# A change to a kernel

A Trainium2 kernel in raw Bass. Each change is traced through the code before it is run; then its result is given, and at the end why.

## The inputs

From the reference program:

~~~python
D_MODEL = 1024
BATCH = 1
SEQ = 256
DEPTH = 2
DEC_BATCH = 8
DEC_SEQ = 1
PAST_LEN = 2048
PAGE_SIZE = 128
N_META = 16
EPS = 1e-6
N_EVEN = (DEPTH + 1) // 2
N_ODD = DEPTH // 2
D_POOL = D_MODEL // 2
POOL_WINDOWS = (2, 4, 8, 16)
N_POOL_GROUPS = len(POOL_WINDOWS)
POOL_GROUP = D_POOL // N_POOL_GROUPS
POOL_BUF = max(POOL_WINDOWS) - 1
D_SSM = D_MODEL - D_POOL
SSM_GROUP = 16
N_SSM_GROUPS = D_SSM // SSM_GROUP
SSM_STATE = 64
D_FF = 2816
GLA_HEADS = 4
GLA_DK = D_MODEL // 2 // GLA_HEADS
GLA_DV = D_MODEL // GLA_HEADS
GLA_KEY = GLA_HEADS * GLA_DK
GLA_VAL = GLA_HEADS * GLA_DV
GLA_GATE_RANK = 16
GLA_GATE_NORM = 16.0
GLA_CHUNK = 64
META_PAD = (-N_META) % GLA_CHUNK
N_EXPERTS = 8
TOP_K = 2
D_EXPERT = 896
kernel_name = "hybrid_pool_s5_gla_moe_step"
~~~

The reference program's inputs, by name, type and shape:

~~~text
x_prompt: float32 [1, 256, 1024]
x_sample: float32 [8, 1, 1024]
state_pool: float32 [1, 8, 15, 512]
state_s5_re: float32 [1, 8, 32, 64]
state_s5_im: float32 [1, 8, 32, 64]
state_gla: float32 [1, 8, 4, 128, 256]
meta_tokens: float32 [16, 1024]
norm_mix_e: float32 [1, 1024]
w_in_e: float32 [1, 1024, 1024]
w_pool: float32 [1, 4, 128, 128]
pool_scale: float32 [1, 512]
s5_a_re: float32 [1, 32, 64]
s5_a_im: float32 [1, 32, 64]
s5_log_dt: float32 [1, 32]
s5_b_re: float32 [1, 32, 64, 16]
s5_b_im: float32 [1, 32, 64, 16]
s5_c_re: float32 [1, 32, 16, 64]
s5_c_im: float32 [1, 32, 16, 64]
s5_d: float32 [1, 512]
w_glu: float32 [1, 512, 512]
b_glu: float32 [1, 512]
w_out_e: float32 [1, 1024, 1024]
norm_ffn_e: float32 [1, 1024]
ffn_w1: float32 [1, 1024, 2816]
ffn_w3: float32 [1, 1024, 2816]
ffn_w2: float32 [1, 2816, 1024]
norm_mix_o: float32 [1, 1024]
w_in_o: float32 [1, 1024, 3072]
w_gk1: float32 [1, 1024, 16]
w_gk2: float32 [1, 16, 512]
b_gk: float32 [1, 512]
gla_norm: float32 [1, 256]
w_out_o: float32 [1, 1024, 1024]
norm_ffn_o: float32 [1, 1024]
w_router: float32 [1, 1024, 8]
moe_w1: float32 [1, 8, 1024, 896]
moe_w3: float32 [1, 8, 1024, 896]
moe_w2: float32 [1, 8, 896, 1024]
norm_final: float32 [1024]
~~~

## The kernel

This version passes the check below. Parts that the changes do not touch are left out, as marked.

~~~python
import math
import concourse.bass as bass
from concourse import mybir
from contextlib import ExitStack
F32 = mybir.dt.float32
U32 = mybir.dt.uint32
ALU = mybir.AluOpType
ACT = mybir.ActivationFunctionType
AX = mybir.AxisListType
P = 128
D = 1024
DC = D // P
NPROMPT = 272
NSAMP = 8
T = NPROMPT + NSAMP
# ... lines 16 to 18 left out
ST = 16
FF = 2816
FC = FF // P
H = 4
DV = 256
VC = DV // P
CH = 68
NCH = NPROMPT // CH
SUB = 17
NSUB = CH // SUB
# ... lines 29 to 36 stand in the diff
W_IN_E, W_GLU, W_OUT_E = 0, 4, 5
FFN_UP = W_OUT_E + 4
FFN_DOWN = FFN_UP + FC
# ... lines 40 to 55 stand in the diff
PI_3 = TWO_PI - PI_1 - PI_2
ROUND = 12582912.0
def build(nc, xT_d, vecs_d, cst_d, sel_d, s5p_d, h0_d, bblk_d, cblk_d, past_d, wpool_d, main_d,
          up_d, down_d, gk1_d, gk2_d, router_d, sgla_d,
          yT_d, poolp_d, pools_d, s5p_out, s5s_out, glap_d, glas_d):
    ctx = ExitStack()
    with ctx:
        def sb(name, shape, dt=F32):
            return ctx.enter_context(nc.sbuf_tensor(name, shape, dt))
        def sem(name):
            return ctx.enter_context(nc.semaphore(name))
        ring = sb("ring", [P, SLOTS, UNIT])
        xT = sb("xT", [P, DC, T])
        xn = sb("xn", [P, DC, T])
# ... lines 70 to 72 left out
        cst = sb("cst", [P, NCST])
        ident = cst[:, C_ID:C_ID + P]
        ones = cst[:, C_ONE:C_ONE + P]
        W = 22400
        work = sb("work", [P, W])
        at = [0]
        def region(*shape, rows=P):
            n = int(math.prod(shape))
            v = work[0:rows, at[0]:at[0] + n]
            at[0] += n
            assert at[0] <= W, at[0]
            if len(shape) == 2:
                v = v.rearrange("p (a b) -> p a b", a=shape[0])
            if len(shape) == 3:
                v = v.rearrange("p (a b c) -> p a b c", a=shape[0], b=shape[1])
            return v
# ... lines 89 to 93 left out
        at[0] = dyn
# ... lines 95 to 115 left out
        at[0] = 0
        hF = region(FC, T)
        silF = region(3, T)
        at[0] = 0
# ... lines 120 to 135 left out
        S = region(H, DV)
# ... lines 137 to 147 left out
        assert at[0] <= W - 560 - DC * NE, at[0]
        at[0] = W - 560 - DC * NE
        assert at[0] >= 0
        router = region(DC, NE)
        oT = xn
        vtok = [sq[0:CH, 0:4, :].rearrange("p a b -> p (a b)")[:, 0:H * DV],
# ... lines 154 to 169 stand in the diff
        units_used = sem("units_used")
        x_loaded, s5_loaded, late_loaded = sem("x_loaded"), sem("s5_loaded"), sem("late_loaded")
        cst_loaded = sem("cst_loaded")
        l1_loaded = sem("l1_loaded")
        sel_loaded = sem("sel_loaded")
        x_ready = sem("x_ready")
        sq_ready, ss_ready, std_ready, xn_ready = (sem(n) for n in ("sq_ready", "ss_ready", "std_ready", "xn_ready"))
        dve_link, act_link, pool_link = sem("dve_link"), sem("act_link"), sem("pool_link")
        dense_done = sem("dense_done")
        u_copied = sem("u_copied")
        s5_dt, s5_arg, s5_trig, s5_tab = sem("s5_dt"), sem("s5_arg"), sem("s5_trig"), sem("s5_tab")
        bu_done, bu_rot = sem("bu_done"), sem("bu_rot")
        scan_done, back_done, y_done, y_out = sem("scan_done"), sem("back_done"), sem("y_done"), sem("y_out")
        hs_ready, ys_done = sem("hs_ready"), sem("ys_done")
        d_ready, pool_out = sem("d_ready"), sem("pool_out")
# ... lines 185 to 191 stand in the diff
        q_copied = sem("q_copied")
        dec_arg, dec_exp, dec_ready = sem("dec_arg"), sem("dec_exp"), sem("dec_ready")
        zero_att = sem("zero_att")
        vtr_done, vtr_copied, ktr_done, ktr_copied = (sem(n) for n in ("vtr_done", "vtr_copied", "ktr_done", "ktr_copied"))
        att_done, att_copied, o_done, o_copied, kv_done, S_ready = (
            sem(n) for n in ("att_done", "att_copied", "o_done", "o_copied", "kv_done", "S_ready"))
        str_done, str_copied, samp_loaded0, samp_loaded1 = (
            sem(n) for n in ("str_done", "str_copied", "samp_loaded0", "samp_loaded1"))
        samp_loaded = [samp_loaded0, samp_loaded1]
        samp_saved = [sem("samp_saved0"), sem("samp_saved1")]
# ... lines 202 to 210 stand in the diff
                return dense_done, 2 * (n + 1)
            if n == W_GLU:
                return dense_done, DENSE_GLU + 4
            if n < FFN_UP:
                return dense_done, DENSE_OUT + 2 * (n - W_OUT_E + 1)
            if n < FFN_DOWN:
                return up_done, n - FFN_UP + 1
            if n < W_IN_O:
                return dense_done, DENSE_DOWN + -(-UT * (n - FFN_DOWN + 1) // FC)
            if n < W_OUT_O:
                return dense_done, DENSE_IN_O + 2 * (n - W_IN_O + 1)
            return dense_done, DENSE_OUT_O + 2 * (n - W_OUT_O + 1)
        def back(i, length):
            return 3 if i >= 3 else i + length - max(x for x in range(length) if x % 3 == i)
        def bc(ap, shape):
            return ap.broadcast_to(shape)
        def tokens(ap, h=None):
            return ap[:, :, 0:NPROMPT]
        block = ctx.enter_context(nc.Block())
        @block.sync
        def _(sp):
            for n in range(MOE):
# ... lines 233 to 257 stand in the diff
                pool.wait_ge(scan_done, j + 1)
                if j >= 2:
                    pool.wait_ge(y_done, j - 1)
                g = scanned[:, j % 2]
                nc.gpsimd.tensor_tensor(backC[:, j % 2], g, bc(cosT[:, j:j + 1, :], [P, 2, NPROMPT]), ALU.mult)
                nc.gpsimd.tensor_tensor(backS[:, j % 2], g, bc(sinT[:, j:j + 1, :], [P, 2, NPROMPT]),
                                        ALU.mult).then_inc(back_done, 1)
            pool.wait_ge(s5_states, 1)
            pool.dma_start(s5p_out, glast).then_inc(states_out, 16)
            pool.wait_ge(hs_ready, 1)
            pool.dma_start(s5s_out, hS).then_inc(states_out, 16)
# ... lines 269 to 278 left out
            pool.dma_start(glap_d, S).then_inc(states_out, 16)
            pool.wait_ge(states_out, 3 * 16)
        @block.scalar
        def _(act):
            links = [0]
            def link(ins):
                links[0] += 1
                ins.then_inc(act_link, 1)
                act.wait_ge(act_link, links[0])
            act.dma_start(xT[:, :, :], xT_d).then_inc(x_loaded, 16)
            act.dma_start(cst[:, :], cst_d).then_inc(cst_loaded, 16)
# ... lines 290 to 296 left out
            def squares(i, k):
                if i:
                    act.wait_ge(x_ready, 8 * (i - 1) + k + 1)
                nc.scalar.activation(sq[:, k, :], xT[:, k, :], ACT.Square).then_inc(sq_ready, 1)
            def std(i):
                act.wait_ge(ss_ready, i + 1)
                nc.scalar.activation(rstd[:, :], pairs[2][:, 1, 0:T], ACT.Sqrt, scale=1.0 / D,
                                     bias=cst[:, C_EPS:C_EPS + 1]).then_inc(std_ready, 1)
            act.wait_ge(s5_loaded, 16)
            nc.scalar.activation(par[:, 0], s5p[:, 2], ACT.Exp).then_inc(s5_dt, 1)
# ... lines 307 to 315 left out
            def copy_u(o):
                act.wait_ge(dense_done, o + 1)
                if o < 4:
                    nc.scalar.copy(ycat[:, 4 + o, :], banks[o % 2][:, 0:T]).then_inc(u_copied, 1)
                else:
# ... lines 321 to 323 left out
                    nc.scalar.copy(pbuf[:, g, :, PAST], banks[o % 2][:, NPROMPT:T]).then_inc(u_copied, 1)
            copy_u(0)
            copy_u(1)
            for j in range(ST):
# ... lines 328 to 333 left out
                if 8 <= j < 12:
                    g = j - 8
                    act.wait_ge(dense_done, 9 + g)
# ... lines 337 to 341 left out
            for m in range(4):
                act.wait_ge(dense_done, 13 + m)
                if m >= 2:
                    act.wait_ge(gated, m - 1)
# ... lines 346 to 350 left out
            act.wait_ge(states_out, 2 * 16)
            act.dma_start(gk1, gk1_d).then_inc(l1_loaded, 16)
            act.dma_start(gk2, gk2_d).then_inc(l1_loaded, 16)
            act.dma_start(router, router_d).then_inc(l1_loaded, 16)
            with act.Fori(0, 2) as r:
                for i in range(SLOTS):
                    act.wait_ge(up_done, SLOTS * r + (i + 1))
                    act.wait_ge(gated, SLOTS * r + (GATED0 + i - back(i, SLOTS) + 1))
                    nc.scalar.activation(silF[:, i % 3, :], pairs[i % 3][:, 0, 0:T], ACT.Silu).then_inc(sil_done, 1)
# ... lines 360 to 363 left out
            nc.scalar.copy(low, pairs[2][0:16, 0, 0:T]).then_inc(low_copied, 1)
# ... lines 365 to 373 left out
            for o in range(16):
                act.wait_ge(dense_done, DB + o + 1)
                b = banks[(DB + o) % 2][:, 0:T]
                if o < 4:
                    nc.scalar.mul(qT[:, o, :], b, float(P) ** -0.5).then_inc(q_copied, 1)
                elif o < 8:
                    nc.scalar.copy(kT[:, o - 4, :], b).then_inc(q_copied, 1)
                else:
                    nc.scalar.copy(vT[:, o - 8, :], b).then_inc(q_copied, 1)
            for n, t in enumerate([qd] + kd):
                act.wait_ge(dec_arg, n + 1)
                nc.scalar.activation(t, t, ACT.Exp).then_inc(dec_exp, 1)
            nc.scalar.activation(qe, bT, ACT.Exp).then_inc(dec_exp, 1)
            act.wait_ge(dec_arg, 6)
            nc.scalar.activation(ke, ke, ACT.Exp).then_inc(dec_exp, 1)
            act.wait_ge(dec_arg, 7)
            nc.scalar.activation(elast, elast, ACT.Exp).then_inc(dec_exp, 1)
            nc.scalar.activation(egS, gx[:, :, NPROMPT:T], ACT.Exp).then_inc(dec_exp, 1)
            for o in range(16, 24):
                act.wait_ge(dense_done, DB + o + 1)
                nc.scalar.activation(gS[:, o - 16, :], banks[(DB + o) % 2][:, 0:T], ACT.Silu).then_inc(q_copied, 1)
# ... lines 395 to 408 left out
            nc.scalar.copy(ktokS, pairs[0][0:NSAMP, 0, :]).then_inc(str_copied, 1)
            nc.scalar.copy(vtokS[:, 0:512], pairs[0][0:NSAMP, 1, :]).then_inc(str_copied, 1)
            nc.scalar.copy(vtokS[:, 512:1024], pairs[1][0:NSAMP, 0, :]).then_inc(str_copied, 1)
# ... lines 412 to 415 left out
            for p in range(NSAMP // 2):
                act.wait_ge(samp_ready, H * (p + 1))
                act.dma_start(glas_d[:, 2 * p:2 * p + 2], samp[p % 2]).then_inc(samp_saved[p % 2], 16)
                if p + 2 < NSAMP // 2:
                    act.wait_ge(so_done, p + 1)
                    act.wait_ge(samp_saved[p % 2], 16)
                    load_pair(p + 2)
            act.wait_ge(so_done, NSAMP // 2)
            nc.scalar.copy(oT[:, :, NPROMPT:T],
                           pairs[1][:, 1, 0:DC * NSAMP].rearrange("p (b a) -> p a b", a=DC)).then_inc(so_copied, 1)
# ... lines 426 to 428 left out
                nc.scalar.activation(sq[:, k, :], oT[:, k, :], ACT.Square).then_inc(osq_ready, 1)
            for h in range(H):
                act.wait_ge(oss_done, h + 1)
                nc.scalar.activation(rms[:, h, :], pairs[h % 2][:, 0, 0:T], ACT.Sqrt, scale=1.0 / DV,
                                     bias=cst[:, C_EPS:C_EPS + 1]).then_inc(ostd_ready, 1)
# ... lines 434 to 452 stand in the diff
            std(4)
            for k in range(DC):
                act.wait_ge(xn_ready, 8 * 4 + k + 1)
                act.dma_start(yT_d[:, k, :], xn[:, k, :]).then_inc(y_saved, 16)
            for s in (0, 1):
                act.wait_ge(samp_saved[s], 16 * NSAMP // 4)
# ... lines 459 to 461 left out
        def _(dve):
            links = [0]
            def link(ins):
                links[0] += 1
                ins.then_inc(dve_link, 1)
                dve.wait_ge(dve_link, links[0])
# ... lines 468 to 476 left out
            def residual(first):
                for m in range(DC):
                    dve.wait_ge(dense_done, first + m + 1)
                    v.tensor_tensor(xT[:, m, :], xT[:, m, :], banks[m % 2][:, 0:T], ALU.add).then_inc(x_ready, 1)
# ... lines 481 to 493 left out
            v.tensor_scalar(carg, t1, -1.0, math.pi / 2, ALU.mult, ALU.add).then_inc(s5_arg, 1)
# ... lines 495 to 548 left out
            v.tensor_scalar(cf[:, 2], w0, -1.0, None, ALU.mult).then_inc(s5_folded, 1)
# ... lines 550 to 570 left out
            def skip(c):
# ... lines 572 to 574 left out
                v.scalar_tensor_tensor(z[:, c, 0:NPROMPT], ycat[:, 4 + c, 0:NPROMPT], vecs[:, V_D + c:V_D + c + 1],
                                       pairs[2][:, c % 2, 0:NPROMPT], ALU.mult, ALU.add).then_inc(yp_out, 1)
            for j in range(ST):
                dve.wait_ge(bu_done, j + 1)
                src = pairs[j % 2][:, :, 0:NPROMPT]
                v.tensor_copy(buS[:, :, j, :], pairs[j % 2][:, :, NPROMPT:T])
                v.tensor_tensor(rotA, src, bc(cosT[:, j:j + 1, :], [P, 2, NPROMPT]), ALU.mult)
                ins = v.tensor_tensor(rotB, src, bc(sinT[:, j:j + 1, :], [P, 2, NPROMPT]), ALU.mult)
# ... lines 583 to 599 left out
            shp = [P, ST, NSAMP]
# ... lines 601 to 633 left out
            for m in range(4):
                dve.wait_ge(sig_ready, m + 1)
                v.tensor_tensor(ycat[:, 4 + m, :], z[:, m, :], sig[:, m % 2, :], ALU.mult).then_inc(gated, 1)
            residual(DENSE_OUT)
            normalize(1)
            with dve.Fori(0, 2) as r:
                for i in range(SLOTS):
                    dve.wait_ge(sil_done, SLOTS * r + (i + 1))
                    v.tensor_tensor(hF[:, bass.ds(SLOTS * r + i, 1), :].rearrange("p a b -> p (a b)"),
                                    silF[:, i % 3, :], pairs[i % 3][:, 1, 0:T], ALU.mult).then_inc(gated, 1)
# ... lines 644 to 656 left out
            v.tensor_tensor(qd.rearrange("p h (n s) -> p (h n) s", s=SUB), b_sub,
                            bc(b_sub[:, :, MID:MID + 1], [P, HN * NSUB, SUB]), ALU.subtract).then_inc(dec_arg, 1)
# ... lines 659 to 665 left out
            v.tensor_copy(elast.rearrange("p h n -> p (h n)").unsqueeze(2), b_ch[:, :, CH - 1:CH]).then_inc(dec_arg, 1)
# ... lines 667 to 680 left out
            for c in range(NCH):
# ... lines 682 to 693 left out
                for h in range(H):
# ... lines 695 to 698 left out
                    else:
                        if h == 0:
                            dve.wait_ge(S_ready, H * c)
                        v.scalar_tensor_tensor(S[:, h, :], S[:, h, :], elast[:, h, c:c + 1], kv,
                                               ALU.mult, ALU.add).then_inc(S_ready, 1)
# ... lines 704 to 714 left out
            for h in range(H):
# ... lines 716 to 718 left out
                    last = v.scalar_tensor_tensor(oG[:, VC * h + c, :], oT[:, VC * h + c, :],
                                                  vecs[:, V_GNORM + c:V_GNORM + c + 1], rms[:, h, :],
                                                  ALU.mult, ALU.mult)
                link(last)
                dve.wait_ge(q_copied, 24)
                v.tensor_tensor(oG[:, VC * h:VC * h + VC, :], oG[:, VC * h:VC * h + VC, :],
# ... lines 725 to 736 stand in the diff
            link(v.tensor_reduce(sm, lg, AX.X, ALU.add))
            link(v.reciprocal(sm, sm))
            link(v.tensor_tensor(pr, lg, bc(sm.unsqueeze(2), shp), ALU.mult))
            for t in range(NRT):
# ... lines 741 to 767 stand in the diff
            mm = nc.tensor.matmul
            def slot(n):
                return ring[:, n % SLOTS, :].rearrange("p (t m) -> p t m", m=P)
            def unit_loaded(n):
                pe.wait_ge(slot_full[n % SLOTS], 16 * (n // SLOTS + 1))
            def bank_free(d):
# ... lines 774 to 781 left out
                elif d < DENSE_IN_O + 2:
                    pe.wait_ge(x_ready, d - DENSE_OUT - 1)
                elif d < DENSE_OUT_O + 2:
                    pe.wait_ge(q_copied, d - DENSE_IN_O - 1)
                else:
                    pe.wait_ge(x_ready, d - DENSE_OUT_O - 1 + 16)
            def dense(d, unit, tile, kc, rhs, ready=None):
# ... lines 789 to 797 left out
                last.then_inc(dense_done, 1)
# ... lines 799 to 810 left out
            def y_tile(j):
                c, r = j // 4, 32 * (j % 4)
                if j == 0:
                    pe.wait_ge(s5_folded, 1)
                if j % 4 == 0 and c >= 2:
                    pe.wait_ge(yp_out, c - 1)
# ... lines 817 to 821 left out
                mm(out, cf[:, 2, j, :], backC[:, j % 2, 1], start=False, stop=True).then_inc(y_done, 1)
            for j in range(ST):
# ... lines 824 to 834 left out
                if 8 <= j < 12:
# ... lines 836 to 838 left out
                    mm(banks[g % 2][:, 0:T], wpool[:, g, :], ycat[:, g, :], start=True, stop=True
                       ).then_inc(dense_done, 1)
# ... lines 841 to 852 left out
            for m in range(DC):
                if m == 0:
                    pe.wait_ge(pool_out, 4)
                    pe.wait_ge(gated, 4)
# ... lines 857 to 859 left out
            with pe.Fori(0, 2) as r:
                for i in range(SLOTS):
                    s = (FFN_UP + i) % SLOTS
                    pe.wait_ge(slot_full[s], 16 * r + 16 * ((FFN_UP + i) // SLOTS + 1))
                    pe.wait_ge(gated, SLOTS * r + (GATED0 + i - back(i, SLOTS) + 1))
# ... lines 865 to 868 left out
                    last.then_inc(up_done, 1)
# ... lines 870 to 935 left out
            for part in range(3):
                for k in range(4):
                    src = kT[:, k, NPROMPT:T] if part == 0 else vT[:, 4 * (part - 1) + k, NPROMPT:T]
# ... lines 939 to 958 left out
            for h in range(H):
# ... lines 960 to 962 left out
                for c in range(VC):
                    last = mm(pairs[h % 2][:, 0, 0:T], ones, sq[:, VC * h + c, :], start=(c == 0), stop=(c == VC - 1))
                last.then_inc(oss_done, 1)
            pe.wait_ge(og_ready, H)
            for m in range(DC):
                dense(DENSE_OUT_O + m, W_OUT_O, DC * m, DC, oG)
            sum_squares(3)
# ... lines 970 to 1012 stand in the diff
    import concourse.bacc as bacc
    from concourse import mybir as mb
    from concourse.bass_utils import run_bass_kernel_spmd as run
    a = {k: np.asarray(v) for k, v in inputs.items()}
    f = np.float32
    def features(x):
        return x.reshape(x.shape[0], -1, P).transpose(2, 1, 0)
    def tiles(w):
        K, M = w.shape
        return w.reshape(K // P, P, M // P, P).transpose(2, 0, 1, 3)
    def units(t, n):
        t = t.reshape(-1, n, P, P)
        return t.transpose(0, 2, 1, 3).reshape(t.shape[0], P, n * P)
    x = np.concatenate([a["meta_tokens"], a["x_prompt"][0], a["x_sample"][:, 0]], axis=0)
    ins = {"xT": features(x)}
    vec = np.concatenate([a["norm_mix_e"][0], a["norm_ffn_e"][0], a["norm_mix_o"][0], a["norm_ffn_o"][0],
                          a["norm_final"], a["pool_scale"][0], a["s5_d"][0], a["b_glu"][0], a["b_gk"][0],
                          a["gla_norm"][0]])
    ins["vecs"] = vec.reshape(-1, P).T
    cst = np.zeros((P, NCST), f)
# ... lines 1033 to 1039 stand in the diff
    cst[:, C_EPS] = EPS
    ins["cst"] = cst
    sel = np.zeros((NE, NE, P), f)
    sel[np.arange(NE), np.arange(NE)] = 1
    ins["sel"] = sel
    def states(s):
        s = s.reshape(s.shape[:-2] + (ST, P))
        return np.moveaxis(np.moveaxis(s, -1, 0), -1, 1)
# ... lines 1048 to 1059 left out
    ins["bblk"] = bb.reshape(P, 4, 2, P)
    ins["cblk"] = cc.reshape(P, 2, ST, 32)
    ins["past"] = a["state_pool"][0].reshape(NSAMP, PAST, NG, P).transpose(3, 2, 0, 1)
    ins["wpool"] = a["w_pool"][0].transpose(1, 0, 2)
    win = tiles(a["w_in_e"][0])
    up = np.stack([tiles(a["ffn_w1"][0]), tiles(a["ffn_w3"][0])], 1)
# ... lines 1066 to 1074 stand in the diff
    ins["sgla"] = a["state_gla"][0].transpose(2, 0, 1, 3)
    outs = [("yT", (P, DC, T)), ("poolp", (P, NG, PAST)), ("pools", (P, NG, NSAMP, PAST)),
            ("s5prompt", (P, 2, ST)), ("s5samp", (P, 2, ST, NSAMP)), ("glap", (P, H, DV)),
            ("glas", (P, NSAMP, H, DV))]
    nc = bacc.Bacc("TRN2", target_bir_lowering=False, num_devices=1)
    arrays, args = {}, []
    for name, v in ins.items():
        v = np.ascontiguousarray(v)
# ... lines 1083 to 1097 left out
    return tuple(np.ascontiguousarray(v) for v in res)
~~~

## The check

Each version is built for the chip and then run in the instruction-level simulator with its race detector on. The run must end, and the outputs must be finite and agree with the reference within bounds. A version can fail by a data race, a semaphore race, a deadlock, NaN or inf, wrong values, a read of memory that it has not written, or a refusal by the build. The simulator fills memory that was never written with NaN and refuses most reads of bytes that still belong to an earlier tile.

## Change 1, to the kernel above

~~~diff
--- before.py
+++ after.py
@@ -29,8 +29,12 @@
 MID = SUB // 2
 NE = 8
 EC = 896 // P
-RT = 70
-NRT = T // RT
+CAP = 128
+EW = EC * P
+HW = EW // 2
+NRT = 3
+RT = -(-T // NRT)
+RT0 = [0, RT, T - RT]
 UT = 16
 UNIT = UT * P
 SLOTS = 11
@@ -40,16 +44,16 @@
 W_IN_O = FFN_DOWN + FC * DC // UT
 W_OUT_O = W_IN_O + 12
 MOE = W_OUT_O + 4
-DOWN_UNIT = 2 * EC * P
-PER_EXPERT = EC + DC // 2
 DENSE_POOL, DENSE_GLU, DENSE_OUT, DENSE_DOWN, DENSE_IN_O, DENSE_OUT_O, DENSE_MOE = 8, 12, 16, 24, 32, 56, 64
 GATED0 = 4
 V_NORM = [0, 8, 16, 24, 32]
 V_PSCALE, V_D, V_BGLU, V_BGK, V_GNORM = 40, 44, 48, 52, 56
 NVEC = 58
-C_ID, C_ONE, C_MASK, C_IOTA, C_CNT, C_RESET, C_SEL = 0, 128, 256, 324, 332, 396, 668
-C_EPS = C_SEL
-NCST = C_EPS + 1
+C_ID, C_ONE, C_MASK, C_IOTA = 0, 128, 256, 324
+C_CNT, C_RESET, C_EPS = C_IOTA + P, C_IOTA + P + 64, C_IOTA + P + 64 + NPROMPT
+C_OWN = C_EPS + 1
+C_SLOT = C_OWN + NRT
+NCST = C_SLOT + 1
 TWO_PI = 2 * math.pi
 PI_1 = 6.28125
 PI_2 = 0.0019350051879882812
@@ -154,16 +158,37 @@
                 sq[0:CH, 4:8, :].rearrange("p a b -> p (a b)")[:, 0:H * DV]]
         oG = vT
         at[0] = 0
+        xtok = region(NRT, D, rows=RT)
+        selT = region(NE, T)
+        pick = region(NRT, CAP, rows=RT)
+        xg = region(DC, CAP)
+        silG = region(2, HW)
+        hs = region(2, HW)
+        hG = region(EC, CAP)
+        yS = region(D)
+        gslot = region(1)
+        sel = region(NE, P, rows=NE)
+        mT = region(T, rows=NE)
+        posT = region(T, rows=NE)
+        onesT = region(T, rows=NE)
+        top = region(1, rows=1)
         gbc = region(NE, T)
         hM = region(EC, T)
-        silM = region(3, T)
-        gpre = region(3, T)
-        sel = region(NE, P, rows=NE)
+        silM = region(T)
+        gpre = region(T)
         gT = region(T, rows=NE)
+        base = region(2, rows=1)
+        assert at[0] <= W - 560 - DC * NE, at[0]
         at[0] = W - 560
         rt = region(16, NRT * NE, rows=RT)
         rsc = region(8, NRT, rows=RT)
+        rtile = [rt[:, n].rearrange("p (t e) -> p t e", t=NRT) for n in range(16)]
+        lg, pr, mx8, ix, gates, oh2, taken, postok, gover = rtile[:9]
         idx = sb("idx", [RT, NRT * 8], U32)
+        more = sb("more", [1, 1], mybir.dt.int32)
+        ringf = ring[:, :, :].rearrange("p s n -> p (s n)")
+        up_slot = [ringf[:, k * 2 * EW:(k + 1) * 2 * EW] for k in range(DC)]
+        down_slot = [ringf[:, DC * 2 * EW + f * D:DC * 2 * EW + (f + 1) * D] for f in range(EC)]
         banks = [ctx.enter_context(nc.psum_tensor(f"bank{i}", [P, 512], F32)) for i in range(2)]
         pairs = [ctx.enter_context(nc.psum_tensor(f"pair{i}", [P, 2, 512], F32)) for i in range(3)]
         slot_full = [sem(f"slot_full{s}") for s in range(SLOTS)]
@@ -185,7 +210,7 @@
         z_ready, sig_ready, gated = sem("z_ready"), sem("sig_ready"), sem("gated")
         up_done, sil_done = sem("up_done"), sem("sil_done")
         states_out, pool_states = sem("states_out"), sem("pool_states")
-        s5_folded, gpre_done, yp_out = sem("s5_folded"), sem("gpre_done"), sem("yp_out")
+        s5_folded, yp_out = sem("s5_folded"), sem("yp_out")
         s5_states = sem("s5_states")
         low_done, low_copied, gk_done, gx_ready, gl_ready, b_ready = (
             sem(n) for n in ("low_done", "low_copied", "gk_done", "gx_ready", "gl_ready", "b_ready"))
@@ -202,9 +227,20 @@
         vblk_ready, outer_done, samp_ready, so_done, so_copied = (
             sem(n) for n in ("vblk_ready", "outer_done", "samp_ready", "so_done", "so_copied"))
         osq_ready, oss_done, ostd_ready, og_ready = (sem(n) for n in ("osq_ready", "oss_done", "ostd_ready", "og_ready"))
-        logit_done, shifted, exped, gate_ready, gtr_done, gT_ready, gbc_done, gbc_copied = (
-            sem(n) for n in ("logit_done", "shifted", "exped", "gate_ready", "gtr_done", "gT_ready", "gbc_done", "gbc_copied"))
-        down_done = sem("down_done")
+        logit_done, shifted, exped, taken_ready, mtr_done, pos_ready, ptr_done = (
+            sem(n) for n in ("logit_done", "shifted", "exped", "taken_ready", "mtr_done", "pos_ready", "ptr_done"))
+        xtr_done, xtr_copied, pbc_done, selT_ready, more_ready = (
+            sem(n) for n in ("xtr_done", "xtr_copied", "pbc_done", "selT_ready", "more_ready"))
+        up_full = [sem(f"up_full{k}") for k in range(DC)]
+        down_full = [sem(f"down_full{f}") for f in range(EC)]
+        pick_ready, gate_done, gate_copied, gath_done, xg_copied = (
+            sem(n) for n in ("pick_ready", "gate_done", "gate_copied", "gath_done", "xg_copied"))
+        up_used, silg_done, hs_ready2, tr_done, hT_copied, down_used, y_copied, sc_done = (
+            sem(n) for n in ("up_used", "silg_done", "hs_ready2", "tr_done", "hT_copied", "down_used", "y_copied",
+                             "sc_done"))
+        fb_tr, fb_gT, fb_gbc, fb_copied, fb_full, fb_up, fb_sil, fb_gpre, fb_gated, fb_down, fb_x = (
+            sem(n) for n in ("fb_tr", "fb_gT", "fb_gbc", "fb_copied", "fb_full", "fb_up", "fb_sil", "fb_gpre",
+                             "fb_gated", "fb_down", "fb_x"))
         y_saved = sem("y_saved")
         def unit_end(n):
             if n < W_GLU:
@@ -233,25 +269,41 @@
                 if n >= SLOTS:
                     sp.wait_ge(*unit_end(n - SLOTS))
                 sp.dma_start(ring[:, n % SLOTS, :], main_d[n, :, :]).then_inc(slot_full[n % SLOTS], 16)
-            def load_expert_unit(e, i):
-                s = (MOE + i) % SLOTS
-                if i < EC:
-                    src = up_d[bass.ds(e * EC + i, 1), :, :]
-                    sp.dma_start(ring[:, s, :], src.rearrange("o p n -> p (o n)")).then_inc(slot_full[s], 16)
-                else:
-                    src = down_d[bass.ds(e * (DC // 2) + (i - EC), 1), :, :]
-                    sp.dma_start(ring[:, s, 0:DOWN_UNIT], src.rearrange("o p n -> p (o n)")
-                                 ).then_inc(slot_full[s], 16)
-            for i in range(PER_EXPERT):
-                sp.wait_ge(*unit_end(MOE + i - SLOTS))
-                load_expert_unit(0, i)
+            def load_up(e, k, done):
+                sp.dma_start(up_slot[k], up_d[bass.ds(e * DC + k, 1), :, :].rearrange("o p n -> p (o n)")
+                             ).then_inc(done, 16)
+            def load_down(e, f, done):
+                sp.dma_start(down_slot[f], down_d[bass.ds(e * EC + f, 1), :, :].rearrange("o p n -> p (o n)")
+                             ).then_inc(done, 16)
+            def wait_main(slot):
+                first, last = slot
+                sp.wait_ge(*unit_end(max(n for n in range(MOE) if first // UNIT <= n % SLOTS <= (last - 1) // UNIT)))
+            for k in range(DC):
+                wait_main((k * 2 * EW, (k + 1) * 2 * EW))
+                load_up(0, k, up_full[k])
+            for f in range(EC):
+                wait_main((DC * 2 * EW + f * D, DC * 2 * EW + (f + 1) * D))
+                load_down(0, f, down_full[f])
             with sp.Fori(1, NE) as e:
-                for i in range(PER_EXPERT):
-                    if i < EC:
-                        sp.wait_ge(up_done, EC * e + (FC - EC + i + 1))
-                    else:
-                        sp.wait_ge(dense_done, DC * e + (DENSE_MOE - DC + 2 * (i - EC + 1)))
-                    load_expert_unit(e, i)
+                for k in range(DC):
+                    sp.wait_ge(up_used, DC * e + (k + 1 - DC))
+                    load_up(e, k, up_full[k])
+                for f in range(EC):
+                    sp.wait_ge(down_used, EC * e + (f + 1 - EC))
+                    load_down(e, f, down_full[f])
+            sp.wait_ge(more_ready, 1)
+            flag = sp.value_load(more[0:1, 0:1], min_val=0, max_val=1)
+            with sp.If(flag):
+                def load_all(e):
+                    for k in range(DC):
+                        load_up(e, k, fb_full)
+                    for f in range(EC):
+                        load_down(e, f, fb_full)
+                sp.wait_ge(fb_gbc, NE)
+                load_all(0)
+                with sp.Fori(1, NE) as e:
+                    sp.wait_ge(fb_down, DC * e)
+                    load_all(e)
         @block.gpsimd
         def _(pool):
             for j in range(ST):
@@ -434,19 +486,58 @@
             for k in range(DC):
                 squares(3, k)
             std(3)
+            for b in (0, 1):
+                act.wait_ge(samp_saved[b], 16 * NSAMP // 4)
+            act.wait_ge(states_out, 3 * 16)
             act.dma_start(sel, sel_d).then_inc(sel_loaded, 16)
-            act.wait_ge(shifted, 1)
-            nc.scalar.activation(rt[:, 0], rt[:, 0], ACT.Exp).then_inc(exped, 1)
-            act.wait_ge(gtr_done, 1)
-            nc.scalar.copy(gT, pairs[0][0:NE, 1, 0:T]).then_inc(gT_ready, 1)
-            for e in range(NE):
-                act.wait_ge(gbc_done, e + 1)
-                nc.scalar.copy(gbc[:, e, :], pairs[1 + e % 2][:, 0, 0:T]).then_inc(gbc_copied, 1)
-            with act.Fori(0, NE) as e:
-                for i in range(EC):
-                    act.wait_ge(up_done, EC * e + (FC + i + 1))
-                    act.wait_ge(gated, EC * e + (GATED0 + FC + i - back(i, EC) + 1))
-                    nc.scalar.activation(silM[:, i % 3, :], pairs[i % 3][:, 0, 0:T], ACT.Silu).then_inc(sil_done, 1)
+            for t in range(NRT):
+                act.wait_ge(xtr_done, t + 1)
+                for u in range(2):
+                    last = nc.scalar.copy(xtok[:, t, u * 512:(u + 1) * 512], pairs[t % 2][0:RT, u, :])
+                last.then_inc(xtr_copied, 1)
+                if t == 0:
+                    act.wait_ge(shifted, 1)
+                    nc.scalar.activation(lg, lg, ACT.Exp).then_inc(exped, 1)
+            def copy_tokens(e):
+                for u in range(2):
+                    act.wait_ge(gath_done, 2 * e + (u + 1))
+                    nc.scalar.copy(xg[:, 4 * u:4 * u + 4, :],
+                                   banks[u][:, :].rearrange("p (a b) -> p a b", a=4)).then_inc(xg_copied, 1)
+            def silu_and_transposes(e):
+                act.wait_ge(up_used, DC * e + DC)
+                nc.scalar.activation(silG, pairs[0][:, :, 0:HW], ACT.Silu).then_inc(silg_done, 1)
+                for u in range(2):
+                    n = 4 if u == 0 else EC - 4
+                    act.wait_ge(tr_done, 2 * e + (u + 1))
+                    nc.scalar.copy(hG[:, 4 * u:4 * u + n, :],
+                                   banks[u][:, 0:n * CAP].rearrange("p (a b) -> p a b", a=n)).then_inc(hT_copied, 1)
+            def copy_output(e):
+                act.wait_ge(down_used, EC * e + EC)
+                for u in range(2):
+                    nc.scalar.copy(yS[:, u * 512:(u + 1) * 512], pairs[2][:, u, :]).then_inc(y_copied, 1)
+            copy_tokens(0)
+            silu_and_transposes(0)
+            copy_tokens(1)
+            copy_output(0)
+            with act.Fori(1, NE - 1) as e:
+                silu_and_transposes(e)
+                copy_tokens(e + 1)
+                copy_output(e)
+            silu_and_transposes(NE - 1)
+            copy_output(NE - 1)
+            act.wait_ge(more_ready, 1)
+            flag = act.value_load(more[0:1, 0:1], min_val=0, max_val=1)
+            with act.If(flag):
+                act.wait_ge(fb_tr, 1)
+                nc.scalar.copy(gT, banks[1][0:NE, 0:T]).then_inc(fb_gT, 1)
+                for e in range(NE):
+                    act.wait_ge(fb_gbc, e + 1)
+                    nc.scalar.copy(gbc[:, e, :], pairs[1][:, e % 2, 0:T]).then_inc(fb_copied, 1)
+                with act.Fori(0, NE) as e:
+                    for i in range(EC):
+                        act.wait_ge(fb_up, EC * e + (i + 1))
+                        nc.scalar.activation(silM, pairs[0][:, 0, 0:T], ACT.Silu).then_inc(fb_sil, 1)
+                act.wait_ge(fb_x, 1 + NE * DC)
             for k in range(DC):
                 act.wait_ge(x_ready, 8 * (3 + NE) + k + 1 - 8 + 0)
                 nc.scalar.activation(sq[:, k, :], xT[:, k, :], ACT.Square).then_inc(sq_ready, 1)
@@ -725,12 +816,16 @@
                                 gS[:, VC * h:VC * h + VC, :], ALU.mult).then_inc(og_ready, 1)
             residual(DENSE_OUT_O)
             normalize(3)
-            lg, pr, mx8, ix, oh1, oh2 = (rt[:, n].rearrange("p (t e) -> p t e", t=NRT) for n in range(6))
             shp = [RT, NRT, NE]
             mx, sm, den = (rsc[:, n] for n in range(3))
             iota = bc(cst[0:RT, C_IOTA:C_IOTA + NE].unsqueeze(1), shp)
+            own = bc(cst[0:RT, C_OWN:C_OWN + NRT].unsqueeze(2), shp)
+            for b in (0, 1):
+                dve.wait_ge(samp_saved[b], 16 * NSAMP // 4)
+            dve.wait_ge(states_out, 3 * 16)
+            v.memset(onesT, 1.0)
             dve.wait_ge(logit_done, 1)
-            lp = pairs[0][0:RT, 0, 0:NRT * NE].rearrange("p (t e) -> p t e", t=NRT)
+            lp = banks[0][0:RT, 0:NRT * NE].rearrange("p (t e) -> p t e", t=NRT)
             link(v.tensor_reduce(mx, lp, AX.X, ALU.max))
             v.tensor_tensor(lg, lp, bc(mx.unsqueeze(2), shp), ALU.subtract).then_inc(shifted, 1)
             dve.wait_ge(exped, 1)
@@ -741,27 +836,79 @@
                 link(v.max(mx8[:, t, :], pr[:, t, :]))
                 link(v.max_index(idx[:, t * 8:(t + 1) * 8], mx8[:, t, :], pr[:, t, :]))
             link(v.tensor_copy(ix.rearrange("p t e -> p (t e)"), idx[:, :]))
-            v.tensor_tensor(oh1, iota, bc(ix[:, :, 0:1], shp), ALU.is_equal)
-            v.tensor_tensor(oh2, iota, bc(ix[:, :, 1:2], shp), ALU.is_equal)
+            v.tensor_tensor(gates, iota, bc(ix[:, :, 0:1], shp), ALU.is_equal)
+            link(v.tensor_tensor(oh2, iota, bc(ix[:, :, 1:2], shp), ALU.is_equal))
+            v.tensor_tensor(taken, gates, oh2, ALU.add).then_inc(taken_ready, 1)
             link(v.tensor_tensor(den, mx8[:, :, 0], mx8[:, :, 1], ALU.add))
             link(v.reciprocal(den, den))
-            v.tensor_tensor(oh1, oh1, bc(mx8[:, :, 0:1], shp), ALU.mult)
+            v.tensor_tensor(gates, gates, bc(mx8[:, :, 0:1], shp), ALU.mult)
             link(v.tensor_tensor(oh2, oh2, bc(mx8[:, :, 1:2], shp), ALU.mult))
-            link(v.tensor_tensor(oh1, oh1, oh2, ALU.add))
-            v.tensor_tensor(oh1, oh1, bc(den.unsqueeze(2), shp), ALU.mult).then_inc(gate_ready, 1)
-            dve.wait_ge(gbc_copied, NE)
-            with dve.Fori(0, NE) as e:
-                for i in range(EC):
-                    dve.wait_ge(sil_done, EC * e + (FC + i + 1))
-                    v.tensor_tensor(gpre[:, i % 3, :], silM[:, i % 3, :], pairs[i % 3][:, 1, 0:T],
-                                    ALU.mult).then_inc(gpre_done, 1)
-                    dve.wait_ge(gpre_done, EC * e + (i + 1))
-                    v.tensor_tensor(hM[:, i, :], gpre[:, i % 3, :],
-                                    gbc[:, bass.ds(e, 1), :].rearrange("p a b -> p (a b)"),
-                                    ALU.mult).then_inc(gated, 1)
+            link(v.tensor_tensor(gates, gates, oh2, ALU.add))
+            link(v.tensor_tensor(gates, gates, bc(den.unsqueeze(2), shp), ALU.mult))
+            dve.wait_ge(mtr_done, 1)
+            link(v.tensor_copy(mT, banks[1][0:NE, 0:T]))
+            link(v.tensor_tensor_scan(posT, onesT, mT, 0.0, ALU.mult, ALU.add))
+            link(v.tensor_tensor(mT, mT, posT, ALU.mult))
+            v.tensor_scalar(mT, mT, -1.0, None, ALU.add).then_inc(pos_ready, 1)
+            dve.wait_ge(ptr_done, 1)
+            link(v.tensor_scalar(postok, banks[0][0:RT, 0:NRT * NE].rearrange("p (t e) -> p t e", t=NRT),
+                                 1.0, None, ALU.add))
+            link(v.tensor_tensor(postok, postok, own, ALU.mult))
+            link(v.tensor_scalar(postok, postok, -1.0, None, ALU.add))
+            link(v.tensor_reduce(top, banks[0][0:1, 64:64 + NE], AX.X, ALU.max))
+            link(v.tensor_scalar(top, top, float(CAP), None, ALU.is_gt))
+            v.tensor_copy(more[0:1, 0:1], top).then_inc(more_ready, 1)
+            link(v.tensor_scalar(gover, postok, float(CAP), None, ALU.is_ge))
+            link(v.tensor_tensor(gover, gover, gates, ALU.mult))
+            def make_pick(e):
+                v.tensor_tensor(pick, bc(cst[0:RT, C_IOTA:C_IOTA + CAP].unsqueeze(1), [RT, NRT, CAP]),
+                                bc(postok[:, :, bass.ds(e, 1)], [RT, NRT, CAP]), ALU.is_equal).then_inc(pick_ready, 1)
+            def copy_gates(e):
+                dve.wait_ge(gate_done, e + 1)
+                v.tensor_copy(gslot, pairs[2][:, 0, 0:1]).then_inc(gate_copied, 1)
+            def hidden(e):
+                dve.wait_ge(gate_copied, e + 1)
+                dve.wait_ge(silg_done, e + 1)
+                v.scalar_tensor_tensor(hs, pairs[1][:, :, 0:HW], gslot[:, 0:1], silG, ALU.mult, ALU.mult
+                                       ).then_inc(hs_ready2, 1)
+            def add_output(e):
                 for m in range(DC):
-                    dve.wait_ge(dense_done, DC * e + (DENSE_MOE + m + 1))
+                    dve.wait_ge(sc_done, DC * e + (m + 1))
                     v.tensor_tensor(xT[:, m, :], xT[:, m, :], banks[m % 2][:, 0:T], ALU.add).then_inc(x_ready, 1)
+            make_pick(0)
+            for e in range(NE):
+                dve.wait_ge(pbc_done, e + 1)
+                v.tensor_scalar(selT[:, e, :], pairs[2][:, e % 2, 0:T], cst[:, C_SLOT:C_SLOT + 1], None,
+                                ALU.is_equal).then_inc(selT_ready, 1)
+            copy_gates(0)
+            hidden(0)
+            dve.wait_ge(gath_done, 2)
+            make_pick(1)
+            copy_gates(1)
+            with dve.Fori(1, NE - 1) as e:
+                hidden(e)
+                dve.wait_ge(gath_done, 2 * e + 2)
+                make_pick(e + 1)
+                add_output(e - 1)
+                copy_gates(e + 1)
+            hidden(NE - 1)
+            add_output(NE - 2)
+            add_output(NE - 1)
+            flag = dve.value_load(more[0:1, 0:1], min_val=0, max_val=1)
+            with dve.If(flag):
+                v.memset(base[:, 0:1], 0.0).then_inc(fb_gated, 1)
+                v.memset(base[:, 1:2], 0.0).then_inc(fb_x, 1)
+                dve.wait_ge(fb_copied, NE)
+                with dve.Fori(0, NE) as e:
+                    for i in range(EC):
+                        dve.wait_ge(fb_sil, EC * e + (i + 1))
+                        v.tensor_tensor(gpre, silM, pairs[0][:, 1, 0:T], ALU.mult).then_inc(fb_gpre, 1)
+                        dve.wait_ge(fb_gpre, EC * e + (i + 1))
+                        v.tensor_tensor(hM[:, i, :], gpre, gbc[:, bass.ds(e, 1), :].rearrange("p a b -> p (a b)"),
+                                        ALU.mult).then_inc(fb_gated, 1)
+                    for m in range(DC):
+                        dve.wait_ge(fb_down, DC * e + (m + 1))
+                        v.tensor_tensor(xT[:, m, :], xT[:, m, :], banks[m % 2][:, 0:T], ALU.add).then_inc(fb_x, 1)
             normalize(4)
         @block.tensor
         def _(pe):
@@ -970,43 +1117,133 @@
             pe.wait_ge(xn_ready, 4 * DC)
             for t in range(NRT):
                 for k in range(DC):
-                    last = mm(pairs[0][0:RT, 0, t * NE:(t + 1) * NE], xn[:, k, t * RT:(t + 1) * RT], router[:, k, :],
+                    last = mm(banks[0][0:RT, t * NE:(t + 1) * NE], xn[:, k, RT0[t]:RT0[t] + RT], router[:, k, :],
                               start=(k == 0), stop=(k == DC - 1))
             last.then_inc(logit_done, 1)
-            pe.wait_ge(gate_ready, 1)
             for t in range(NRT):
-                last = nc.tensor.transpose(pairs[0][0:NE, 1, t * RT:(t + 1) * RT], rt[:, 4, t * NE:(t + 1) * NE],
-                                           cst[0:RT, C_ID:C_ID + RT])
-            last.then_inc(gtr_done, 1)
-            pe.wait_ge(gT_ready, 1)
+                if t >= 2:
+                    pe.wait_ge(xtr_copied, t - 1)
+                for k in range(DC):
+                    last = nc.tensor.transpose(pairs[t % 2][0:RT, k // 4, (k % 4) * P:(k % 4 + 1) * P],
+                                               xn[:, k, RT0[t]:RT0[t] + RT], ident)
+                last.then_inc(xtr_done, 1)
+            def expert_rows(src):
+                for t in (NRT - 1, *range(NRT - 1)):
+                    last = nc.tensor.transpose(banks[1][0:NE, RT0[t]:RT0[t] + RT], src[:, t, :],
+                                               cst[0:RT, C_ID:C_ID + RT])
+                return last
+            pe.wait_ge(taken_ready, 1)
+            expert_rows(taken).then_inc(mtr_done, 1)
+            pe.wait_ge(pos_ready, 1)
+            for t in range(NRT):
+                nc.tensor.transpose(banks[0][0:RT, t * NE:(t + 1) * NE], mT[:, RT0[t]:RT0[t] + RT],
+                                    cst[0:NE, C_ID:C_ID + NE])
+            nc.tensor.transpose(banks[0][0:1, 64:64 + NE], posT[:, T - 1:T], cst[0:NE, C_ID:C_ID + NE]
+                                ).then_inc(ptr_done, 1)
             pe.wait_ge(sel_loaded, 16)
             for e in range(NE):
                 if e >= 2:
-                    pe.wait_ge(gbc_copied, e - 1)
-                mm(pairs[1 + e % 2][:, 0, 0:T], sel[:, e, :], gT, start=True, stop=True).then_inc(gbc_done, 1)
-            pe.wait_ge(gbc_copied, NE)
-            with pe.Fori(0, NE) as e:
-                for i in range(EC):
-                    s = (MOE + i) % SLOTS
-                    pe.wait_ge(slot_full[s], 16 * e + 16 * ((MOE + i) // SLOTS + 1))
-                    pe.wait_ge(gated, EC * e + (GATED0 + FC + i - back(i, EC) + 1))
+                    pe.wait_ge(selT_ready, e - 1)
+                mm(pairs[2][:, e % 2, 0:T], sel[:, e, :], mT, start=True, stop=True).then_inc(pbc_done, 1)
+            def gather(e):
+                pe.wait_ge(pick_ready, e + 1)
+                for t in range(NRT):
+                    last = mm(pairs[2][:, 0, 0:1], pick[:, t, :], gates[:, t, bass.ds(e, 1)],
+                              start=(t == 0), stop=(t == NRT - 1))
+                last.then_inc(gate_done, 1)
+                for k in range(DC):
+                    for t in range(NRT):
+                        last = mm(banks[k // 4][:, (k % 4) * CAP:(k % 4 + 1) * CAP], xtok[:, t, k * P:(k + 1) * P],
+                                  pick[:, t, :], start=(t == 0), stop=(t == NRT - 1))
+                    if k % 4 == 3:
+                        last.then_inc(gath_done, 1)
+            def up(e):
+                for k in range(DC):
+                    if k % 4 == 0:
+                        pe.wait_ge(xg_copied, 2 * e + (k // 4 + 1))
+                    pe.wait_ge(up_full[k], 16 * e + 16)
                     for x in range(2):
-                        for k in range(DC):
-                            last = mm(pairs[i % 3][:, x, 0:T], slot(s)[:, DC * x + k, :], xn[:, k, :],
+                        for u in range(2):
+                            last = mm(pairs[x][:, u, 0:HW], xg[:, k, :],
+                                      up_slot[k][:, x * EW + u * HW:x * EW + (u + 1) * HW],
                                       start=(k == 0), stop=(k == DC - 1))
-                    last.then_inc(up_done, 1)
+                    last.then_inc(up_used, 1)
+            def scatter(e):
+                pe.wait_ge(y_copied, 2 * e + 2)
                 for m in range(DC):
-                    n = MOE + EC + m // 2
-                    s = n % SLOTS
-                    if m % 2 == 0:
-                        pe.wait_ge(slot_full[s], 16 * e + 16 * (n // SLOTS + 1))
-                    pe.wait_ge(x_ready, DC * e + (3 * DC + m - 1))
-                    for k in range(EC):
+                    if m >= 2:
+                        pe.wait_ge(x_ready, DC * e + (3 * DC + m - 1))
+                    mm(banks[m % 2][:, 0:T], yS[:, m * P:(m + 1) * P],
+                       selT[:, bass.ds(e, 1), :].rearrange("p a b -> p (a b)"), start=True, stop=True
+                       ).then_inc(sc_done, 1)
+            def transposes(e):
+                pe.wait_ge(hs_ready2, e + 1)
+                for f in range(EC):
+                    h = hs.rearrange("p a b -> p (a b)")[:, f * P:(f + 1) * P]
+                    last = nc.tensor.transpose(banks[f // 4][:, (f % 4) * CAP:(f % 4 + 1) * CAP], h, ident)
+                    if f in (3, EC - 1):
+                        last.then_inc(tr_done, 1)
+            def down(e):
+                pe.wait_ge(hT_copied, 2 * e + 2)
+                for f in range(EC):
+                    pe.wait_ge(down_full[f], 16 * e + 16)
+                    for u in range(2):
+                        last = mm(pairs[2][:, u, :], hG[:, f, :], down_slot[f][:, u * 512:(u + 1) * 512],
+                                  start=(f == 0), stop=(f == EC - 1))
+                    last.then_inc(down_used, 1)
+            pe.wait_ge(selT_ready, NE)
+            pe.wait_ge(xtr_copied, NRT)
+            gather(0)
+            up(0)
+            transposes(0)
+            pe.wait_ge(hT_copied, 2)
+            pe.wait_ge(gate_copied, 1)
+            gather(1)
+            pe.wait_ge(gate_copied, 2)
+            down(0)
+            with pe.Fori(1, NE - 1) as e:
+                up(e)
+                scatter(e - 1)
+                pe.wait_ge(x_ready, DC * e + 3 * DC)
+                transposes(e)
+                pe.wait_ge(hT_copied, 2 * e + 2)
+                gather(e + 1)
+                pe.wait_ge(gate_copied, e + 2)
+                down(e)
+            up(NE - 1)
+            scatter(NE - 2)
+            pe.wait_ge(x_ready, DC * (NE - 1) + 3 * DC)
+            transposes(NE - 1)
+            down(NE - 1)
+            scatter(NE - 1)
+            pe.wait_ge(more_ready, 1)
+            flag = pe.value_load(more[0:1, 0:1], min_val=0, max_val=1)
+            with pe.If(flag):
+                pe.wait_ge(x_ready, DC * (NE + 3))
+                expert_rows(gover).then_inc(fb_tr, 1)
+                pe.wait_ge(fb_gT, 1)
+                for e in range(NE):
+                    if e >= 2:
+                        pe.wait_ge(fb_copied, e - 1)
+                    mm(pairs[1][:, e % 2, 0:T], sel[:, e, :], gT, start=True, stop=True).then_inc(fb_gbc, 1)
+                with pe.Fori(0, NE) as e:
+                    pe.wait_ge(fb_full, 16 * (DC + EC) * e + 16 * (DC + EC))
+                    for i in range(EC):
+                        pe.wait_ge(fb_gated, EC * e + (i + 1))
+                        for x in range(2):
+                            for k in range(DC):
+                                c = x * EW + i * P
+                                last = mm(pairs[0][:, x, 0:T], up_slot[k][:, c:c + P], xn[:, k, :],
+                                          start=(k == 0), stop=(k == DC - 1))
+                        last.then_inc(fb_up, 1)
+                    for m in range(DC):
                         if m == 0:
-                            pe.wait_ge(gated, EC * e + (GATED0 + FC + k + 1))
-                        last = mm(banks[m % 2][:, 0:T], slot(s)[:, EC * (m % 2) + k, :], hM[:, k, :],
-                                  start=(k == 0), stop=(k == EC - 1))
-                    last.then_inc(dense_done, 1)
+                            pe.wait_ge(fb_gated, EC * e + (EC + 1))
+                        pe.wait_ge(fb_x, DC * e + (m + 1))
+                        for f in range(EC):
+                            last = mm(banks[m % 2][:, 0:T], down_slot[f][:, m * P:(m + 1) * P], hM[:, f, :],
+                                      start=(f == 0), stop=(f == EC - 1))
+                        last.then_inc(fb_down, 1)
             sum_squares(4)
 def kernel(**inputs):
     import numpy as np
@@ -1033,7 +1270,10 @@
     cst[:, C_ID:C_ID + P] = np.eye(P)
     cst[:, C_ONE:C_ONE + P] = 1
     cst[:CH, C_MASK:C_MASK + CH] = np.triu(np.ones((CH, CH)))
-    cst[:, C_IOTA:C_IOTA + NE] = np.arange(NE)
+    cst[:, C_IOTA:C_IOTA + P] = np.arange(P)
+    cst[:, C_SLOT] = np.arange(P)
+    cst[:, C_OWN:C_OWN + NRT] = 1
+    cst[:NRT * RT - T, C_OWN + NRT - 1] = 0
     for g in range(NG):
         cst[:, C_CNT + 16 * g:C_CNT + 16 * g + 16] = 1.0 / np.minimum(np.arange(16) + 1, 2 << g)
     cst[:, C_RESET:C_RESET + NPROMPT] = np.arange(NPROMPT) % CH != 0
@@ -1066,9 +1306,8 @@
     ins["main"] = np.concatenate([units(t, UT) for t in (
         np.concatenate([win[4:], win[:4]]), tiles(a["w_glu"][0]), tiles(a["w_out_e"][0]), up,
         tiles(a["ffn_w2"][0]), tiles(a["w_in_o"][0]), tiles(a["w_out_o"][0]))])
-    ins["up"] = units(np.stack([np.stack([tiles(a["moe_w1"][0, e]), tiles(a["moe_w3"][0, e])], 1)
-                                for e in range(NE)]), UT)
-    ins["down"] = units(np.stack([tiles(a["moe_w2"][0, e]) for e in range(NE)]), 2 * EC)
+    ins["up"] = np.concatenate([a["moe_w1"][0], a["moe_w3"][0]], axis=2).reshape(NE * DC, P, 2 * EW)
+    ins["down"] = a["moe_w2"][0].reshape(NE * EC, P, D)
     ins["gk1"] = a["w_gk1"][0].reshape(DC, P, 16).transpose(1, 0, 2)
     ins["gk2"] = a["w_gk2"][0]
     ins["router"] = a["w_router"][0].reshape(DC, P, NE).transpose(1, 0, 2)
~~~

### Trace

1. Hunks, in order.
 - Constants: RT=94, NRT=3, RT0=[0,94,186], EW=896, HW=448, CAP=128. The cst columns move.
 - Regions: xtok, selT, pick, xg, silG, hs, hG, yS, gslot, sel, mT, posT, onesT, top and the fallback buffers. The ring is viewed flat as `up_slot`, `down_slot`; `more` is int32.
 - Semaphores: about fifty new names.
 - SP: per-k and per-f expert loads, then an `If`. ACT: token, silu, transpose and output copies. DVE: ranks, pick, selT, hidden, adds. PE: transposes, gather, up, scatter, down, fallback.
 - Host: cst, `up`, `down` layouts.

2. Work space. xtok 3072, selT 2240 (5312), pick 384 (5696), xg 1024 (6720), silG, hs, hG 896 each (9408), yS 1024 (10432), gslot 1, sel 1024 (11457), mT/posT/onesT 840 (12297), top 1, gbc 2240 (14538), hM 1960 (16498), silM/gpre/gT 840 (17338), base 2: 17340. The bound is 22400-560-64=21776. rt and rsc take 384+24=408 of 560. The router columns start at 21776 and stay untouched.

3. SBUF total. cst is 324+128+64+272=788, then EPS, three OWN, SLOT: 793 columns, up from 669 (+496 B). idx falls by 32 B and `more` adds a few. Bytes: ring 90112, work 89600, xT and xn 17920, cst 3172, idx 96, more 4: 200904. The declarations of sq, rstd and vecs are not printed; at their apparent shapes they add 8960+1120+232, giving 211216 against about 208 KiB. It fits by about 1.6 KB on that reading.

4. Ring views. Up ends at 8*1792=14336, down at 14336+7168=21504, below 22528. MOE is 58, so units 47..57 end in slots 3..10,0,1,2. `wait_main` for k=0 picks 55, k=1 picks 56, k=2 and 3 pick 57 (dense_done 64), k=4 picks 48. Each is the last reader of the slots spanned, and PE completes matmuls in order. For e=1, k=0 SP waits `up_used` 1, which follows PE's own wait on `up_full[0]` at 16, so no two transfers share a count in flight.

5. Does anything old still live where the new buffers go? ACT and DVE wait both `samp_saved` at 32 and `states_out` at 48. `std(3)` follows PE's output projection; DVE's residual follows dense_done 64. xtok is written only after `xtr_done`, and PE had waited `xn_ready` 32. Pool's middle lines are not printed; its last DMA is covered by 48.

6. Token tiles overlap: 94..187 and 186..279. `cst[:NRT * RT - T, C_OWN + NRT - 1] = 0` clears rows 0 and 1 of the third tile, so tokens 186 and 187 belong to tile 1. Their postok becomes (p+1)*0-1=-1, pick is zero, and gover is zero. `expert_rows` writes tile 2 first, then 0, 1, so tile 1 overwrites the two shared columns. Counts are therefore not doubled.

7. Ranks. The scan gives an inclusive count; `mT*posT-1` gives -1 or the slot. banks[0] is rewritten by PE after `pos_ready`, past DVE's logit read. `top` reads columns 64 to 71 of row 0, which the transpose of `posT[:, T - 1:T]` wrote. In-place scaling of gates follows the linked den and reciprocal, after `taken` was computed. PE reads taken only after `taken_ready`. onesT is written before the linked chain that leads to the scan.

8. Broadcast: PE puts row e in pairs[2][:, e%2] and waits `selT_ready` e-1 from e=2. Bank 1 of pairs[2] last held norm 3's sum, read by `std(3)` before `xn_ready` 32. selT is 1 where the slot equals the partition number; C_SLOT holds 0..127.

9. Expert 0. gather(0) waits pick_ready 1, after every DVE read of banks[0]. It writes pairs[2][:,0,0:1], then banks. K=94, all rows of xtok and pick are written. ACT copies banks[0] at gath_done 1 while PE fills banks[1]: different banks. up(0) accumulates four groups in four banks, N=448 ≤ 512. ACT reads pairs[0]; DVE reads pairs[1], with one PSUM input in `scalar_tensor_tensor`. transposes(0) reuse banks after xg_copied 2. gather(1) waits hT_copied 2, gate_copied 1, pick_ready 2; down(0) waits gate_copied 2 before taking pairs[2].

10. Could gslot be overwritten before hidden(0) has read it? `copy_gates(1)` waits gate_done 2, issued after transposes(0), which waited hs_ready2 1. The same chain protects silG and pairs[0], pairs[1] from expert 1. hs is rewritten only after silg_done of the next expert, hence after the PE transposes.

11. Loop at e=3. PE: up(3) waits xg_copied 7, 8, which also frees banks. scatter(2) waits y_copied 6, so pairs[2] is read out. m=2 waits x_ready 16+24+1=41; 24 earlier adds plus 16 plus one matches. Then x_ready 48 precedes transposes(3). DVE: hidden(3) needs silg_done 4, obtainable from up(3) without scatter; gath_done 8 came from the previous trip; make_pick(4); add_output(2) feeds PE; copy_gates(4) waits gate_done 5. PE's gate_copied 5 follows. ACT: silu, tokens 4 at gath_done 9, 10, output at down_used 28. No cycle appears.

12. Last trips. The loops stop at e=6; copy_tokens(7) and gather(7) occur there. PE then runs up(7), scatter(6), x_ready 80, transposes(7), down(7), scatter(7). DVE runs hidden(7), add_output(6), add_output(7). x_ready ends at 88; ACT's final squares wait 81..88.

13. Removed waits: the old gbc, gpre and dense_done MoE waits go with their instructions. No printed consumer after the change expects dense_done beyond 64 or gated beyond the FFN. In the printed code, final `sum_squares(4)` uses pairs[2], copied out before y_copied 16.

14. Values. xg is [feature, slot]; up yields [slot, ff]; hs carries the gate; seven transposes cover 896; down yields [slot, D]; scatter yields [feature, T]. `up` concatenates w1 and w3 as `x * EW` expects, `down` has 128-row blocks. Empty slots give zero.

15. Flag and fallback. SP, ACT and PE wait more_ready. DVE loads `more` after the linked gover operations, which complete after its copy. Inside: fb_full waits the entire 240 per expert; SP reloads after fb_down 8e; fb_gated and fb_x start at 1 by two memsets. Tile i=0 waits 1, down waits 7e+8, x adds match 8e+m+1. ACT waits fb_x 65 before squares. The form `If(flag)` with a bare register, and `value_load` on PE, are builder matters the Trainium skill does not describe.

16. Semaphores: the printed names come to roughly 140, against the 256 on the core, of which some are reserved.

17. Weighing. No ordering, count or shape fault appears. The riskiest new access is the pairs[2] sharing between gate column and down output; `pe.wait_ge(gate_copied, e + 2)` and `pe.wait_ge(y_copied, 2 * e + 2)` close it. Remaining doubt lies in the build (branch form, SBUF margin) and hidden lines. The forecast is a pass.

Verdict before the run: it passes the check (chance of passing: 80 in 100).

### Result

The version passed the check.

## Why change 1 passed

A near version failed with a data race:

~~~text
RaceCondition: Single-core race (core 0)
WRITE(work) without proper synchronization with prior op READ(work) that updates samp_saved1 to 32, but this WRITE only waited on samp_saved1 >= 16. Both are SDMA packets (numbered per (queue, engine) ring, over the whole run, in the order their producers registered them): prior is packets on HWDGE queue of Activation (qActDynamicHW) engines 0,1,2,3,4,5,6,7,8,9,10,11,12,13,14,15 (#21 on engine 0); current is packets on HWDGE queue of Activation (qActDynamicHW) engines 0,1,2,3,4,5,6,7 (#22 on engine 0): the two DMAs spray these bytes over their engines differently (or the simulator does not kno [cut]
[cut]
~~~

From that version to this one:

~~~diff
--- before.py
+++ after.py
@@ -487,4 +487,7 @@
                 squares(3, k)
             std(3)
+            for b in (0, 1):
+                act.wait_ge(samp_saved[b], 16 * NSAMP // 4)
+            act.wait_ge(states_out, 3 * 16)
             act.dma_start(sel, sel_d).then_inc(sel_loaded, 16)
             for t in range(NRT):
@@ -818,4 +821,7 @@
             iota = bc(cst[0:RT, C_IOTA:C_IOTA + NE].unsqueeze(1), shp)
             own = bc(cst[0:RT, C_OWN:C_OWN + NRT].unsqueeze(2), shp)
+            for b in (0, 1):
+                dve.wait_ge(samp_saved[b], 16 * NSAMP // 4)
+            dve.wait_ge(states_out, 3 * 16)
             v.memset(onesT, 1.0)
             dve.wait_ge(logit_done, 1)
~~~

The easiest place to break is the reuse of `work`. The new regions at its start take over bytes from which earlier DMAs may still be saving state. `act.dma_start(sel, sel_d)` is the first new write ACT issues. In front of it stand `act.wait_ge(samp_saved[b], 16 * NSAMP // 4)`, that is 32 for each buffer, and `act.wait_ge(states_out, 3 * 16)`; it needs the one on `samp_saved[1]`.

The near version lacked these waits. ACT saves `samp` four times, twice per buffer. Its in-loop wait, `act.wait_ge(samp_saved[p % 2], 16)`, covers only the first save of each. The message reports a WRITE to `work` that had waited only for `samp_saved1 >= 16`, against a READ that takes it to 32. The read is therefore the last save, p = 3. The write is likely the `sel` load: it is on Activation's queue, on engines 0 to 7, which fits its 8 partitions, whereas the save uses 16 engines.

The deciding rule comes from a skill page, and the message ties it to two DMAs that spray these bytes over their engines differently: sharing a queue does not order them, and the full semaphore count shows that the earlier one has finished. The DVE waits do the same for DVE's later writes on saved bytes, such as `gslot`. No run without the DVE waits alone is shown (not run).

On a chip. No chip run of this version is shown, and a pass in the simulator leaves that open.

The trace in hindsight. The forecast was right. Step 5 decided it: it asked what old data still lives where the new buffers go, and closed that with `samp_saved` at 32 and `states_out` at 48 on ACT and DVE, the lines the near version lacked. Recounted: `work` ends at 17340 under 21776, `cst` has 793 columns, the last trip ends at `x_ready` 88. Step 17 ranked the sharing of `pairs[2]` as riskiest, while the near version broke at the reuse treated in step 5. Step 3 rested on unprinted shapes of `sq`, `rstd` and `vecs`, step 5 on unprinted Pool lines, and step 16 on a rough count. The result settles that the build accepts the space, the semaphores and the branch form. Whether the fallback branch was taken is not shown.

To carry over. When a change lays new buffers over memory that earlier DMAs save from, check that each engine's first write there follows, through its own wait or another engine's, the full count of the last save, counting every save per buffer, even when the new write is a DMA on the same queue that sprays these bytes over its engines differently.
